# A change to a kernel

A Trainium2 kernel in raw Bass. Each change is traced through the code before it is run; then its result is given, and at the end why.

## The inputs

From the reference program:

~~~python
D_MODEL = 1024
BATCH = 1
SEQ = 256
DEPTH = 2
MIX_WIDTH = D_MODEL
N_MIXERS = 4
GROUP_WIDTH = MIX_WIDTH // N_MIXERS
N_GROUP_HEADS = 4
HEAD_DIM = GROUP_WIDTH // N_GROUP_HEADS
SHORT_CONV_WIDTH = 3
CHUNK = 128
IDX_HEADS = 4
IDX_DIM = 64
TOPK_MAX = 256
CONF_CONV_WIDTH = 31
Q_BLOCK = 128
ROPE_THETA = 10000.0
FFN_HIDDEN = -(-8 * D_MODEL // (3 * 256)) * 256
NORM_EPS = 1e-6
LN_EPS = 1e-5
NEG = -1e30
SPLIT_SIZES = (GROUP_WIDTH, GROUP_WIDTH, GROUP_WIDTH,
               GROUP_WIDTH, GROUP_WIDTH,
               GROUP_WIDTH, GROUP_WIDTH, GROUP_WIDTH,
               IDX_HEADS * IDX_DIM, IDX_DIM, IDX_HEADS,
               GROUP_WIDTH, GROUP_WIDTH)
IN_COLS = sum(SPLIT_SIZES)
DEPTH_2 = 1
GRID_W = 64
CTX_LEN = 256
D_MIX = D_MODEL
D_MLSTM = D_MIX // 2
MLSTM_HEADS = 4
MLSTM_DH = D_MLSTM // MLSTM_HEADS
QKV_BLOCK = 4
N_QKV_BLOCKS = D_MLSTM // QKV_BLOCK
CONV_K = 3
D_FOURIER = D_MIX - D_MLSTM
FOURIER_GROUPS = 4
D_IN_PROJ = 2 * D_MLSTM + D_FOURIER
def setup_inputs(seed=0):
    out = dict(first_inputs(seed))
    for name, value in second_inputs(seed + 1).items():
        if name != "x":
            out[name + "_2"] = value
    return out
def setup_inputs(seed=0):
    import zlib
    import numpy as np
    out = dict(_drawn_inputs(seed))
    spreads = {}
    factors = {'gmlp_ln_b': 3.81,
     'b_conf': 3.083,
     'g_post_ffn_2': 4.79,
     'mlstm_norm_w_2': 2.848,
     'b_router_group_2': 2.685,
     'b_router_expert_2': 5.661}
    for name, (base, spread) in spreads.items():
        noise = np.random.default_rng([zlib.crc32(name.encode()), seed]).standard_normal(out[name].shape)
        drawn = base * np.exp(spread * noise) if base else spread * noise
        out[name] = jnp.asarray(drawn.astype(out[name].dtype))
    for name, factor in factors.items():
        out[name] = (out[name] * factor).astype(out[name].dtype)
    return out
~~~

## The kernel

This version passes the check below. Parts that the changes do not touch are left out, as marked.

~~~python
from collections import deque
from contextlib import ExitStack
import numpy as np
import concourse.bass as bass
from concourse import mybir
F32, F32R, I32 = mybir.dt.float32, mybir.dt.float32r, mybir.dt.int32
ALU = mybir.AluOpType
ACT = mybir.ActivationFunctionType
AX = mybir.AxisListType
P = 128
T = 256
NT = T // P
D = 1024
KD = D // P
DEPTH = 2
# ... lines 16 to 33 left out
NE, EPG, NG = 16, 4, 4
DE = 512
CAP = 64
FIXED = 4
SORTED = NE - FIXED
OVER = 8
NCHUNK = NE + OVER
PASSES = [(0, 1), (2, 3), (6, 7), (4,), (8, 9), (5,), (10, 11), tuple(range(12, NE))] + [(c, c + 1) for c in range(NE, NCHUNK, 2)]
NPASS = len(PASSES)
MAIN = NPASS - OVER // 2
# ... lines 44 to 47 left out
HALVES = [(p, kind, h, e) for p in range(NPASS) for kind in range(3) for h in range(2) for e in range(len(PASSES[p]))]
EXTRA = 2
PLACES = EXTRA + 2 * RING
LENT_Y, LENT_A = (9,), (17, 18)
LENT = LENT_Y + LENT_A
LATE = (36, 37)
def homes():
    home, before, loads = {}, {}, {}
# ... lines 56 to 73 left out
HOME, BEFORE, LOADS = homes()
T_OFF, T_OVER = NE + OVER - FIXED, 2 * (NE + OVER - FIXED)
GRID_W, POS_BASE, ROPE_THETA = 64, 10000.0, 10000.0
# ... lines 77 to 87 left out
K_ID, K_COS, K_SIN = 0, P, P + 2 * HD
# ... lines 89 to 106 left out
N_SCRATCH = 13440
class Banks:
    def __init__(self):
        self.count, self.at = [0] * 8, {}
# ... lines 111 to 119 left out
    for bank, name in [
        (0, "tx1_00"), (1, "tx1_01"), (2, "tx1_10"), (3, "tx1_11"), (4, "vqi0"), (5, "vqi1"), (6, "kwi0"),
        (7, "kwi1"), (0, "da"), (1, "dg"), (2, "riT0"), (3, "riT1"), (4, "qk0"), (5, "qk1"), (2, "sc0a"),
        (0, "sc0b"), (3, "sc1a"), (6, "sc1b"), (7, "guv0"), (6, "guv1"), (1, "ab"), (4, "ac"), (5, "ah"),
        (2, "rqT0"), (3, "rqT1"), (6, "mix0"), (7, "mix1"), (4, "lg0a"), (2, "lg0b"), (5, "lg1a"), (6, "lg1b"), (7, "cvT"), (0, "ybT"),
        (0, "wo0"), (1, "wo1"), (2, "wo2"), (3, "wo3"), (4, "pT0"), (5, "pT1a"), (6, "pT1b"), (7, "cnT"),
# ... lines 126 to 197 left out
class Results:
    def __init__(self, filled, drained, plan, base):
        self.filled, self.drained, self.plan, self.base = filled, drained, plan, base
    def index(self, name, i):
        bank, n = self.plan.at[name]
        return bank, self.base[bank] + n + i
    def room(self, eng, name, i=0):
        bank, n = self.index(name, i)
        eng.wait_ge(self.drained[bank], n + 1)
    def done(self, ins, name):
        ins.then_inc(self.filled[self.plan.at[name][0]], 1)
    def ready(self, eng, name, i=0):
        bank, n = self.index(name, i)
        eng.wait_ge(self.filled[bank], n + 1)
    def moved(self, ins, name):
        ins.then_inc(self.drained[self.plan.at[name][0]], 1)
    def arrived(self, eng, name, i=0):
        bank, n = self.index(name, i)
        eng.wait_ge(self.drained[bank], n + 2)
# ... lines 217 to 231 left out
def build(nc, a, out):
    ctx = ExitStack()
    with ctx:
        placed = {}
        def sb(name, shape):
            placed[name] = -(-nc.sbuf_base // 32) * 32
            return ctx.enter_context(nc.sbuf_tensor(name, shape, F32))
        def rounded_place(name, of, at, *shape):
            return nc.alloc_sbuf_tensor_at(name, [P, *shape], F32R, offset=placed[of] + 4 * at)
        def sem(name):
            return ctx.enter_context(nc.semaphore(name))
        bank = [ctx.enter_context(nc.psum_tensor(f"bank{n}", [P, 512], F32)) for n in range(8)]
# ... lines 244 to 257 left out
        rstd = sb("rstd", [P, 8])
        half = sb("half", [P, 8])
# ... lines 260 to 334 left out
        gb = again.take(2, D)
# ... lines 336 to 357 left out
        count, start, key, order = again.take(NE), again.take(NE), again.take(SORTED), again.take(SORTED)
# ... lines 359 to 381 left out
        hidden_t = const[:, K_COS + DE:K_COS + 2 * DE].rearrange("p (j s) -> p j s", j=4)
# ... lines 383 to 385 left out
        tmp = Region(scratch, N_SCRATCH, ctx_at).take(4, 512)
# ... lines 387 to 392 left out
        squared = Region(scratch, N_SCRATCH, cb_at).take(NT, D)
# ... lines 394 to 433 left out
        ss_ready, rstd_ready, xn_ready = sem("ss_ready"), sem("rstd_ready"), sem("xn_ready")
# ... lines 435 to 446 left out
        x_ready, zeros_ready, pre_ready, act_ready = sem("x_ready"), sem("zeros_ready"), sem("pre_ready"), sem("act_ready")
# ... lines 448 to 453 left out
        half_in = [sem(f"half{n}_in") for n in range(PLACES + len(LENT) + len(LATE))]
        first_half = [sem(f"{w}_half_used") for w in ("gate", "up", "down")]
# ... lines 456 to 458 left out
        out_ready, out_stored = sem("out_ready"), sem("out_stored")
        block = ctx.enter_context(nc.Block())
        def layer_results(l):
            return Results(filled, drained, LAY, [l * n for n in LAY.count])
        M01, M23 = 32 * DEPTH, 16 * DEPTH
        sec = Results(filled, drained, SEC, [DEPTH * n for n in LAY.count])
        B1, B0 = NFB // 2, (NFB + 1) // 2
        @block.sync
        def _(sp):
# ... lines 468 to 470 left out
            for l in range(DEPTH):
# ... lines 472 to 476 left out
                def ada_part(b):
                    if b >= 2:
                        sp.wait_ge(ada_step, ADA_STEPS * l + 8 * (b - 1))
                    half = slice(2048 * (b % 2), 2048 * (b % 2 + 1))
                    if l == 0:
                        sp.dma_start(m[:, 0, half], a["w_ada"][b // 2, :, half]).then_inc(ada_in[b % 2], 16)
                    else:
                        for j in range(2):
                            sp.dma_start(m[:, b % 2, 2048 * j:2048 * (j + 1)],
                                         a["w_ada"][4 + b // 2 * 2 + j, :, half]).then_inc(ada_in[b % 2], 16)
# ... lines 487 to 539 left out
                if l == DEPTH - 1:
# ... lines 541 to 546 left out
            sp.wait_ge(ada_step, ADA_STEPS * DEPTH)
            for s in range(2):
                sp.dma_start(m[:, s, :], a["w_in_2"][s]).then_inc(m_in[s], 16)
            sp.wait_ge(block_used[1], B1 * DEPTH + 1)
            sp.dma_start(gfin, a["g_final"].partition_broadcast(P)).then_inc(pos_in, 16)
            sp.dma_start(pos.rearrange("p t d -> p (t d)"), a["pos"]).then_inc(pos_in, 16)
            sp.dma_start(gb.rearrange("p q d -> p (q d)"), a["g_post"].partition_broadcast(P)).then_inc(gains_in, 16)
            sp.wait_ge(drained[3], DEPTH * LAY.count[3] + 1)
# ... lines 555 to 563 left out
            def half_piece(expert, kind, h):
                at = slice(kind * 4096 + h * 2048, kind * 4096 + (h + 1) * 2048)
                return a["experts"][bass.ds(expert, 1), :, at].rearrange("a p n -> p (a n)")
            def load_half(q, expert):
                p, kind, h, e = HALVES[q]
# ... lines 569 to 572 left out
                if q in BEFORE:
                    used_p, used, used_h, _ = HALVES[BEFORE[q]]
                    if used_h == 0:
                        sp.wait_ge(first_half[used], used_p + 1)
                    else:
                        sec.ready(sp, (f"eG{used_p}", f"eU{used_p}", f"eD{used_p}1")[used])
                sp.dma_start(ring_half[HOME[q]], src).then_inc(half_in[HOME[q]], 16)
            def load_pass(p, experts):
                for q, (of, _, _, e) in enumerate(HALVES):
                    if of == p and q > LENT[-1]:
                        load_half(q, experts[e])
            def chosen_experts(p):
                return [sp.value_load(table_i[0:1, c - FIXED:c - FIXED + 1], min_val=0, max_val=NE - 1) for c in PASSES[p]]
            def load_first(*qs):
                for q in qs:
                    p, _, _, e = HALVES[q]
                    load_half(q, PASSES[p][e])
# ... lines 590 to 595 left out
            sp.wait_ge(x_ready, 4)
            load_first(*LENT_A)
            for p in range(FIXED // 2):
                load_pass(p, PASSES[p])
            sp.wait_ge(table_ready, 1)
            for p in range(FIXED // 2, MAIN):
                load_pass(p, chosen_experts(p))
            with sp.If(sp.value_load(table_i[0:1, T_OVER:T_OVER + 1], min_val=0, max_val=OVER) > 0):
# ... lines 604 to 612 stand in the diff
                for n, (lhsT, rhs) in enumerate(pairs):
                    ins = pe.matmul(out_, lhsT, rhs, start=first and n == 0, stop=last and n == len(pairs) - 1,
                                    skip_group_check=not (first and last))
                return ins
            def split_chain(out_, pairs, first=True, last=True):
                n = len(pairs)
                for i, ((xh, xl), (wh, wl)) in enumerate(pairs):
                    pe.matmul(out_, xh, wh, start=first and i == 0, stop=False, skip_group_check=True)
                    pe.matmul(out_, xh, wl, start=False, stop=False, skip_group_check=True)
                    ins = pe.matmul(out_, xl, wh, start=False, stop=last and i == n - 1, skip_group_check=True)
# ... lines 623 to 626 left out
            def modulation_sums(l, which):
# ... lines 628 to 631 left out
                for o in which:
# ... lines 633 to 635 left out
                    ins = pe.matmul(bank[5][:, col:col + P], acc[l][:, at:at + P], const[:, K_ONES:K_ONES + P],
# ... lines 637 to 640 left out
            for _ in range(10):
                pe.matmul(bank[7][:, 0:T], hT[:, 0, 0:P], hT[:, 0, :], start=True, stop=True)
            pe.wait_ge(ident_in, 16)
            for l in range(DEPTH):
                res = layer_results(l)
                def to(job):
                    return bank[LAY.at[job][0]]
                def transposes(name, ready):
                    for t in range(NT):
                        if l and name == "tx1":
                            modulation_sums(l - 1, range(12 + 4 * t, 16 + 4 * t))
                        if name == "tx2":
                            pe.wait_ge(tables_in, 16)
                            res.room(pe, "tx2_11")
                            unread(bank[7], (3, 2)[t])
# ... lines 656 to 663 left out
                def token_job(name, w, t):
# ... lines 665 to 667 left out
                    for k in range(KD):
                        n = min(P, (KD - k) * cols)
                        ins = pe.matmul(to(job)[:, 0:n], hT[:, k, t * P:(t + 1) * P], flat_w[:, k * cols:k * cols + n],
                                        start=k == 0, stop=k == KD - 1, skip_group_check=True)
# ... lines 672 to 683 left out
                def split_tokens(name, high, low, t):
                    wh, wl = split_view(high, low)
                    tok = slice(t * P, (t + 1) * P)
# ... lines 687 to 694 left out
                def whole_features(job, w, c0):
                    res.room(pe, job)
                    wk = w.rearrange("p (k n) -> p k n", k=KD)
                    for g in range(2):
                        at = slice(c0 + g * P, c0 + (g + 1) * P)
# ... lines 700 to 911 left out
            def to(job):
                return bank[SEC.at[job][0]]
# ... lines 914 to 1095 left out
            def rows_of_x(t):
# ... lines 1097 to 1099 left out
                pe.wait_ge(x_ready, 2 + t + 1)
# ... lines 1101 to 1107 left out
            def partial_logits(t):
# ... lines 1109 to 1111 left out
                for k in range(KD):
                    g = k % 4
                    ins = pe.matmul(to(f"rp{t}")[32 * g:32 * (g + 1), 0:P], w_all[:, k, :], xT[:, k, t * P:(t + 1) * P],
                                    start=k < 4, stop=k >= 4, skip_group_check=True)
# ... lines 1116 to 1123 left out
            unread(bank[6], 2)
# ... lines 1125 to 1130 left out
            unread(bank[4], 4)
# ... lines 1132 to 1136 left out
            sec.room(pe, "count")
            sec.done(chain(to("count")[:, 0:NE], [(ones, chosen[:, t, :]) for t in range(NT)]), "count")
# ... lines 1139 to 1155 left out
            def scatter(p, results=range(4), last=False):
                for n in results:
                    t, c = n // 2, n % 2
                    if p == 0:
                        sec.room(pe, f"ye{n}")
                    for part in range(2):
                        ins = pe.matmul(bank[n][:, :], choice_t[:, p % TURNS, t * P:(t + 1) * P],
                                        y2[:, part, c * 512:(c + 1) * 512], start=p == 0 and part == 0,
                                        stop=last and part == 1, skip_group_check=True)
                    if last:
                        sec.done(ins, f"ye{n}")
            def pieces_arrived(p, kind, h):
                for e in range(len(PASSES[p])):
                    q = HALVES.index((p, kind, h, e))
                    pe.wait_ge(half_in[HOME[q]], 16 * LOADS[q])
            def weights(p, kind, h, e):
                return ring_half[HOME[HALVES.index((p, kind, h, e))]]
            def parts(p):
                w = P // len(PASSES[p])
                return [(e, slice(e * w, (e + 1) * w)) for e in range(len(PASSES[p]))]
            def expert_product(p, kind, name):
                for h in range(2):
                    pieces_arrived(p, kind, h)
                    for k in range(4 * h, 4 * h + 4):
                        if p == 0 and kind == 0 and k % 2 == 0:
                            sec.arrived(pe, f"first{k // 2}")
                        for e, rows in parts(p):
                            ins = pe.matmul(to(name)[rows, :], xg[:, p % 2, k, rows],
                                            weights(p, kind, h, e)[:, (k - 4 * h) * 512:(k - 4 * h + 1) * 512],
                                            start=k == 0, stop=k == KD - 1, skip_group_check=True)
                    if h == 0:
# ... lines 1187 to 1206 stand in the diff
                    pe.wait_ge(sorted_ready, 1)
                for k in ks:
                    gather(f"eg{k}", k, 512, lambda t: choice_all[:, t, :])
            def expert_pass(p):
                if p >= FIXED // 2:
                    pe.wait_ge(xg_ready, sum(len(q) for q in PASSES[FIXED // 2:p + 1]))
# ... lines 1213 to 1216 left out
                if p:
                    sec.arrived(pe, f"eD{p - 1}1")
                    scatter(p - 1, (0, 1))
# ... lines 1220 to 1224 left out
                if p:
                    scatter(p - 1, (2, 3))
# ... lines 1227 to 1234 left out
            unread(bank[4], 2)
# ... lines 1236 to 1238 left out
            for p in range(MAIN):
                expert_pass(p)
            pe.wait_ge(table_ready, 1)
            with pe.If(pe.value_load(table_i[0:1, T_OVER:T_OVER + 1], min_val=0, max_val=OVER) > 0):
                pe.wait_ge(choice_ready, MAIN)
                transposed_choice(f"es{MAIN}", MAIN)
# ... lines 1245 to 1252 stand in the diff
                act.wait_ge(m_in[s], (M01, M01, M23)[s] + 16)
                if s == 0:
                    act.wait_ge(block_used[1], B1 * DEPTH + 1)
                for j in range(4):
                    at = slice(j * 1024, (j + 1) * 1024)
                    act.activation(high[:, at], m[:, s, at], ACT.Copy).then_inc(w2_hi, 1)
            act.wait_ge(half_ready, 1)
            for l in range(DEPTH):
                res = layer_results(l)
                def to(job):
                    return bank[LAY.at[job][0]]
                def copy(job, dst, src, func=ACT.Copy, last=True):
                    ins = act.activation(dst, src, func)
                    if last:
                        res.moved(ins, job)
                def squares(summed):
                    for t in range(NT):
                        summed(t)
                        act.activation(xn[:, t, :], x[:, t, :], ACT.Square, accum_out=ss[:, t:t + 1]).then_inc(ss_ready, 1)
                def rounded_in(dst, src, subs):
                    for n in subs:
                        at = slice(n * 1024, (n + 1) * 1024)
                        act.activation(dst[:, at], src[:, at], ACT.Copy).then_inc(in_hi, 1)
                if l == 0:
                    squares(lambda t: act.wait_ge(x_in[t], 16))
                else:
                    squares(lambda t: act.wait_ge(drained[2 * t + 1], l * LAY.count[2 * t + 1] + 1))
                for n in range(4):
                    t, b = n // 2, n % 2
                    part = (slice(None), slice(4 * b, 4 * b + 4), slice(t * P, (t + 1) * P))
# ... lines 1283 to 1302 left out
                def vqi_copy(t):
                    res.ready(act, f"vqi{t}")
                    copy(None, zi[:, t, 0:256], to(f"vqi{t}")[:, 256:512], last=False)
# ... lines 1306 to 1378 left out
                for b in range(NFB - 1):
# ... lines 1380 to 1386 left out
                    if l == DEPTH - 1 and b == 2:
                        act.wait_ge(ctx_in, 32)
                        for t in range(NT):
                            act.activation(ctx_junk[:, t, :], ctx_x[:, t, :], ACT.Square, accum_out=ss[:, 2 + t:3 + t])\
                                .then_inc(ss_ready, 1)
# ... lines 1392 to 1399 left out
            def to(job):
                return bank[SEC.at[job][0]]
# ... lines 1402 to 1404 left out
            for t in range(NT):
                layer_results(DEPTH - 1).arrived(act, f"y{2 * t + 1}")
                act.activation(junk[:, t, :], x[:, t, :], ACT.Square, accum_out=ss[:, t:t + 1]).then_inc(ss_ready, 1)
            for t in range(NT):
                act.wait_ge(x_ready, t + 1)
                act.wait_ge(ss_ready, 4 * DEPTH + 2 + t + 1)
                act.activation(junk[:, t, :], x[:, t, :], ACT.Square, accum_out=ss[:, t:t + 1]).then_inc(ss_ready, 1)
            act.wait_ge(ss_ready, 4 * DEPTH + 6)
            def modulated(name, dst, kind, row, high=None, pieces=range(4)):
# ... lines 1414 to 1416 left out
                for n in pieces:
# ... lines 1418 to 1422 left out
                    sec.moved(ins, f"{name}{n}")
# ... lines 1424 to 1437 left out
            for q in range(2):
                sec.ready(act, f"z{q}")
                sec.moved(act.activation(szT[:, 2 * q:2 * q + 2, :], to(f"z{q}")[:, :].rearrange("p (g t) -> p g t", g=2),
# ... lines 1441 to 1451 left out
            sec.moved(act.activation(gf[0:ROWS, :], to("gsum")[64:64 + ROWS, :], ACT.Copy), "gsum")
# ... lines 1453 to 1466 left out
            sec.moved(act.activation(emn, to("rT")[:, 4 * ROWS:6 * ROWS].rearrange("p (t r) -> p t r", t=NT), ACT.Exp,
# ... lines 1468 to 1470 left out
            for h in range(MH):
# ... lines 1472 to 1478 left out
                sec.moved(ins, f"rb{h}")
                if h == 1:
# ... lines 1481 to 1484 left out
                    for j in range(4):
                        act.activation(w_l[:, 3, j * D:(j + 1) * D], m[:, 1, j * D:(j + 1) * D], ACT.Copy).then_inc(wo_hi, 1)
            act.wait_ge(m_in[0], M01 + 32)
            for j in range(4):
                act.activation((wo_a, wo_b)[j // 2][:, j % 2, :], m[:, 0, j * D:(j + 1) * D], ACT.Copy).then_inc(wo_hi, 1)
            for p in range(2):
# ... lines 1491 to 1493 left out
                    ins = act.activation(hm[:, h, :], to(f"hT{p}")[:, g * T:(g + 1) * T], ACT.Identity,
                                         scale=prm2[:, C2_NORM + h:C2_NORM + h + 1])
                sec.moved(ins, f"hT{p}")
            for h in range(MH):
                act.wait_ge(y_ready, h + 1)
                act.activation(y_h[:, 4 + h, :], yT[:, h, :], ACT.Copy).then_inc(y_hi, 1)
            def result_squares(name, squares):
# ... lines 1501 to 1507 stand in the diff
            def row_squares(t):
                act.wait_ge(x_ready, 2 + t + 1)
                act.activation(squared[:, t, :], x[:, t, :], ACT.Square, accum_out=ss[:, t:t + 1]).then_inc(ss_ready, 1)
            def rounded_rows(t):
                act.wait_ge(rstd_ready, 4 * DEPTH + 8 + t + 1)
                act.activation(xn_h[:, t, :], x[:, t, :], ACT.Copy, scale=rstd[:, t:t + 1]).then_inc(xh_ready, 1)
# ... lines 1514 to 1525 left out
            def gathered(c):
# ... lines 1527 to 1531 left out
                sec.moved(ins, f"first{c}")
            def gathered_all(p):
                for k in GATHERED.get(p, ()):
                    sec.ready(act, f"eg{k}")
                    sec.moved(act.activation(xg_all[:, k, 0:PAIRS], to(f"eg{k}")[:, :], ACT.Identity, scale=modc[:, 3, k, 0:1],
                                             bias=modc[:, 2, k, 0:1]), f"eg{k}")
            def next_slots(p):
                w = P // len(PASSES[p])
                for e, c in enumerate(PASSES[p]):
# ... lines 1541 to 1544 left out
            def choices(name, p):
                sec.ready(act, name)
                sec.moved(act.activation(choice_t[:, p % TURNS, :].rearrange("p (t q) -> p t q", t=NT),
                                         to(name)[:, 0:2 * (P + 2 * WC)].rearrange("p (t c) -> p t c", t=NT)[:, :, 0:P], ACT.Copy),
                          name)
            def expert_pass(p):
                sec.ready(act, f"eG{p}")
                sec.moved(act.activation(hidden, to(f"eG{p}")[:, :], ACT.Silu), f"eG{p}")
                gathered_all(p)
                copy(f"eh{p}", hidden_t.rearrange("p j s -> p (j s)"), to(f"eh{p}")[:, :])
# ... lines 1555 to 1565 left out
                for c in range(2):
                    name = f"eD{p}{c}"
# ... lines 1568 to 1572 left out
            for p in range(MAIN):
                expert_pass(p)
            act.wait_ge(table_ready, 1)
            with act.If(act.value_load(table_i[0:1, T_OVER:T_OVER + 1], min_val=0, max_val=OVER) > 0):
                next_slots(MAIN)
                act.wait_ge(slot_ready, MAIN + 1)
                choices(f"es{MAIN}", MAIN)
                for p in range(MAIN, NPASS):
                    expert_pass(p)
            result_squares("ye", [xn2[:, n // 2, (n % 2) * 512:(n % 2 + 1) * 512] for n in range(4)])
        @block.vector
        def _(dve):
            dve.memset(half[:, :], -0.5).then_inc(half_ready, 1)
            dve.memset(hT[:, 0, :], 0.0).then_inc(warm_ready, 1)
            def rest_of_columns(s, high, subs=range(4)):
                for j in subs:
                    at = slice(j * 1024, (j + 1) * 1024)
                    dve.wait_ge(w2_hi, 4 * s + j + 1)
                    dve.tensor_tensor(w_l[:, s, at], m[:, s, at], f32(high[:, at]), ALU.subtract).then_inc(w2_lo, 1)
            def modulation(l):
                job, rows = layer_results(l), slice(0, 2 - l)
                got = bank[5][:, 0:2 * 2 * KD].rearrange("p (n k r) -> p n k r", n=2, k=KD)[:, :, :, rows]
# ... lines 1595 to 1599 left out
            for l in range(DEPTH):
# ... lines 1601 to 1604 left out
                def to(job):
                    return bank[LAY.at[job][0]]
                def col(c):
                    return prm[:, c:c + 1]
                def norm(n):
                    for t in range(NT):
                        dve.wait_ge(rstd_ready, 4 * l + 2 * n + t + 1)
                        dve.tensor_scalar(xn[:, t, :], x[:, t, :], rstd[:, t:t + 1], None, ALU.mult).then_inc(xn_ready, 1)
# ... lines 1613 to 1856 left out
                for b in range(NFB - 1):
# ... lines 1858 to 1869 left out
                    if l == DEPTH - 1 and b == 4:
                        for t in range(NT):
                            dve.wait_ge(rstd_ready, 4 * DEPTH + t + 1)
                            dve.tensor_scalar(ctx_x[:, t, :], ctx_x[:, t, :], rstd[:, 2 + t:3 + t], None, ALU.mult).then_inc(xn_ready, 1)
# ... lines 1874 to 1886 left out
            def to(job):
                return bank[SEC.at[job][0]]
# ... lines 1889 to 1891 left out
            def normed(count, src, dst, o):
                for t in range(NT):
                    dve.wait_ge(rstd_ready, 4 * DEPTH + count + t + 1)
                    dve.tensor_scalar(dst[:, t, :], src[:, t, :], rstd[:, o + t:o + t + 1], None, ALU.mult).then_inc(xn_ready, 1)
            modulation(1)
            dve.wait_ge(pos_in, 32)
            for t in range(NT):
                dve.wait_ge(rstd_ready, 4 * DEPTH + 2 + t + 1)
                S.then(dve.scalar_tensor_tensor(x[:, t, :], x[:, t, :], rstd[:, t:t + 1], gfin, ALU.mult, ALU.mult))
                dve.tensor_tensor(x[:, t, :], x[:, t, :], pos[:, t, :], ALU.add).then_inc(x_ready, 1)
            dve.wait_ge(x_ready, 2)
# ... lines 1903 to 1942 left out
            def scan(dst, src, op, start):
                S.did(dve.tensor_tensor_scan(dst[0:MH, :], src[0:MH, :], src[0:MH, :], start, op, ALU.bypass))
                b = slice(32, 32 + MH)
# ... lines 1946 to 1953 left out
            for p in range(2):
                dve.wait_ge(odd_ready, p + 1)
                rows, sums = yT[:, 4 + 2 * p:6 + 2 * p, :], to(f"fy{p}")[:, :].rearrange("p (g t) -> p g t", g=2)
                even, odd = sums[:, :, 1:FREQ - 1], f_odd[:, 2 * p:2 * p + 2, 1:FREQ - 1]
                dve.tensor_copy(rows[:, :, 0:FREQ:FREQ - 1], sums[:, :, 0:FREQ:FREQ - 1])
                dve.tensor_tensor(rows[:, :, 1:FREQ - 1], even, odd, ALU.add)
                sec.moved(dve.tensor_tensor(rows[:, :, T - 1:FREQ - 1:-1], even, odd, ALU.subtract), f"fy{p}")
            def weigh(h):
                dve.wait_ge(e_masked, 4 * h + 4)
                for d in range(2):
                    for n, job in enumerate((f"qk{h}a", f"qk{h}b")):
# ... lines 1965 to 1969 left out
                        if d == 1:
                            sec.moved(ins, job)
                        elif n == 1:
                            ins.then_inc(s_ready, 1)
            def combine(h):
                for d in range(2):
# ... lines 1976 to 1987 left out
                    sec.moved(ins, job)
# ... lines 1989 to 2001 left out
            for n in range(8):
                t, h = n // MH, n % MH
                part = h_rows[:, t, h * DH:(h + 1) * DH]
                ins = dve.tensor_scalar(part, part, bag[:, n, 0:1], rstd[:, n:n + 1], ALU.subtract, ALU.mult)
            ins.then_inc(hn_ready, 1)
            for h in range(MH):
                sec.arrived(dve, f"hT{h // 2}")
                S.then(dve.scalar_tensor_tensor(hm[:, h, :], actT[:, h, CTX:S2], prm2[:, C2_SKIP + h:C2_SKIP + h + 1], hm[:, h, :],
                                                ALU.mult, ALU.add))
                dve.tensor_tensor(yT[:, h, :], hm[:, h, :], szT[:, h, :], ALU.mult).then_inc(y_ready, 1)
                if h % 2:
# ... lines 2013 to 2030 stand in the diff
                S.did(dve.tensor_copy(pick_w[:, i, WC:WC + P], ident))
            for at in (0, P + WC):
                S.did(dve.tensor_scalar(pick_w[:, :, at:at + WC], ident[:, 0:PICKS * WC].rearrange("p (i c) -> p i c", i=PICKS), 0.0, None,
                                        ALU.mult))
            for i in range(PAIRS // P):
                S.did(dve.tensor_scalar(iota[:, i * P:(i + 1) * P], const[:, K_SLOT:K_SLOT + P], float(P * i), None, ALU.add))
            dve.wait_ge(router_in, 32)
            dve.wait_ge(out_half, 1)
            S.did(dve.memset(w_all[:, :, NG + NE:], 0.0))
            S.did(dve.tensor_reduce(w_sel, ident.rearrange("p (g c) -> p c g", g=4), AX.X, ALU.add))
            rank = const[:, K_RANK:K_RANK + EPG]
            S.then(dve.tensor_tensor(ties, rank.unsqueeze(1).to_broadcast([P, EPG, EPG]), rank.unsqueeze(2).to_broadcast([P, EPG, EPG]),
                                     ALU.is_gt))
            S.then(dve.tensor_scalar(ties, ties, -float(np.finfo(np.float32).tiny), None, ALU.mult))
# ... lines 2045 to 2051 stand in the diff
            rest_of_rows_of_x(0)
            copy("t2_11", xT[:, 4:8, P:2 * P], to("t2_11")[:, :].rearrange("p (k q) -> p k q", k=4))
            sec.arrived(dve, "rc")
            for t in range(NT):
                dve.wait_ge(rstd_ready, 4 * DEPTH + 8 + t + 1)
                sec.ready(dve, f"rt{t}")
                sec.moved(dve.scalar_tensor_tensor(logit[:, t].rearrange("p s e -> p (s e)"), to(f"rt{t}")[:, 0:NG + NE],
                                                   rstd[:, t:t + 1], b_all, ALU.mult, ALU.add), f"rt{t}")
# ... lines 2060 to 2080 left out
            sec.moved(dve.scalar_tensor_tensor(place_e, to("rank")[:, 0:2 * NE].rearrange("p (t e) -> p t e", t=NT), 1.0,
# ... lines 2082 to 2086 left out
            def slots(p, place):
                w = P // len(PASSES[p])
                for e, c in enumerate(PASSES[p]):
# ... lines 2090 to 2093 left out
            def weights(p):
                n, c = len(PASSES[p]), PASSES[p][0]
                for t in range(NT):
                    for part, src in enumerate((f32(comb_h[:, :, :]), comb_l)):
                        at = (1 - t) * (P + WC) + part
                        ins = dve.tensor_copy(pick_w[:, p % PICKS, at:at + 2 * n - 1:2], src[:, t, c:c + n])
                return ins
            def choose(p):
                slots(p, place)
                weights(p).then_inc(choice_ready, 1)
            def slot_weights(name, p):
                sec.ready(dve, name)
                w = P // len(PASSES[p])
                for e in range(len(PASSES[p])):
                    rows = slice(e * w, (e + 1) * w)
                    ins = dve.tensor_reduce(slot_w[rows, p % TURNS:p % TURNS + 1],
                                            to(name)[rows, P:P + 2 * WC].rearrange("p (t e n) -> p t e n", t=NT, e=4)[:, :, e, :],
                                            AX.XY, ALU.add)
                ins.then_inc(slot_ready, 1)
            def expert_hidden(p):
                sec.arrived(dve, f"eG{p}")
                sec.ready(dve, f"eU{p}")
                sec.moved(dve.tensor_tensor(hidden, hidden, to(f"eU{p}")[:, :], ALU.mult), f"eU{p}")
            def expert_rows(p):
                for c in range(2):
                    name = f"eD{p}{c}"
                    dve.wait_ge(y_rounded, 2 * p + c + 1)
                    at = slice(c * 512, (c + 1) * 512)
                    sec.moved(dve.scalar_tensor_tensor(y2[:, 1, at], to(name)[:, :], slot_w[:, p % TURNS:p % TURNS + 1],
                                                       f32(y2[:, 0, at]), ALU.mult, ALU.subtract), name)
            def expert_pass(p):
                if p + 2 < NPASS:
# ... lines 2126 to 2132 left out
            fixed = slice(0, FIXED)
# ... lines 2134 to 2143 left out
            weights(1).then_inc(first_weights, 1)
            sec.ready(dve, "count")
            sec.moved(dve.tensor_copy(count, to("count")[:, 0:NE]), "count")
            sec.arrived(dve, "count")
            S.then(dve.tensor_tensor_scan(start, count, count, 0.0, ALU.add, ALU.bypass))
            S.then(dve.tensor_tensor(start, start, count, ALU.subtract))
# ... lines 2150 to 2161 left out
            cand = slice(FIXED, NE)
            steps = const[:, K_SLOT:K_SLOT + NE]
            by_size = masked.rearrange("p t d e -> p (t d e)")[:, 0:SORTED * SORTED].rearrange("p (d e) -> p d e", d=SORTED)
            S.then(dve.scalar_tensor_tensor(key, count[:, cand], float(NE), const[:, K_RANK + FIXED:K_RANK + NE], ALU.mult, ALU.add))
# ... lines 2166 to 2171 left out
            S.then(dve.tensor_scalar(over_x, count, CAP + 0.5, None, ALU.is_gt))
            S.then(dve.memset(over_1, 0.0))
            S.then(dve.scalar_tensor_tensor(over_1[:, cand], order, 2.5, over_x[:, cand], ALU.is_lt, ALU.mult))
            S.then(dve.scalar_tensor_tensor(over_x, count, 2 * CAP + 0.5, over_x, ALU.is_gt, ALU.add))
            S.then(dve.scalar_tensor_tensor(over_x, count, 3 * CAP + 0.5, over_x, ALU.is_gt, ALU.add))
            S.then(dve.tensor_tensor(over_x, over_x, over_1, ALU.subtract))
            S.then(dve.tensor_scalar(small, count[:, cand], CAP / 2 + 0.5, None, ALU.is_gt))
# ... lines 2179 to 2192 left out
            def picked(dst, rows, values):
                n = rows.shape[1]
                part = masked[:, 0, 0:n, :]
                S.then(dve.tensor_tensor(part, rows, values.unsqueeze(1).to_broadcast([P, n, NE]), ALU.mult))
                S.then(dve.tensor_reduce(dst, part, AX.X, ALU.add))
            main_w, over_s = which[:, 0:SORTED, :], slice(SORTED, SORTED + OVER)
            for rows, at in ((main_w, slice(0, SORTED)), (over_w, over_s)):
                picked(table[:, at], rows, const[:, K_RANK:K_RANK + NE])
# ... lines 2201 to 2213 left out
            def picked_both(at, rows, values):
                n = rows.shape[1]
                for t in range(NT):
                    last = S.did(dve.tensor_tensor(masked[:, t, 0:n, :], rows, values[:, t, :].unsqueeze(1).to_broadcast([P, n, NE]),
                                                   ALU.mult))
                S.need(last)
# ... lines 2220 to 2226 left out
            split_weights(slice(FIXED, NCHUNK))
            choose(2)
            expert_rows(0)
            for p in range(1, MAIN):
                expert_pass(p)
            with dve.If(dve.value_load(table_i[0:1, T_OVER:T_OVER + 1], min_val=0, max_val=OVER) > 0):
# ... lines 2233 to 2239 stand in the diff
                pool.sem_inc(drained[n], 1)
            pool.sem_inc(block_used[1], 1)
            pool.wait_ge(half_ready, 1)
            def root(S, dst, src, n, scale, eps, ready):
                v = ms[:, dst:dst + n]
                settle(pool, passed)
# ... lines 2246 to 2249 left out
                pool.tensor_tensor(rstd[:, dst:dst + n], v, half[:, 0:n], ALU.pow).then_inc(ready, 1)
            def row_roots(S, count, o=0):
                for t in range(NT):
                    pool.wait_ge(ss_ready, count + t + 1)
                    root(S, o + t, ss[:, o + t:o + t + 1], 1, 1.0 / D, EPS, rstd_ready)
            for l in range(DEPTH):
# ... lines 2256 to 2285 left out
            S = Steps(pool, pool_step, DEPTH * POOL_STEPS)
            N = 4 * DEPTH
# ... lines 2288 to 2290 left out
            pool.wait_ge(x_ready, 2)
# ... lines 2292 to 2302 left out
            def rest_of_out(n):
                s, j = 1 - n // 4, n % 4
                high = w_l[:, 3, j * D:(j + 1) * D] if s else (wo_a, wo_b)[j // 2][:, j % 2, :]
                pool.wait_ge(wo_hi, n + 2)
                at = slice(j * D, (j + 1) * D)
# ... lines 2308 to 2323 left out
            def result_root(count):
                for t in range(NT):
                    pool.wait_ge(ss_ready, N + count + 2 * t + 2)
# ... lines 2327 to 2333 left out
def constants():
# ... lines 2335 to 2356 left out
    rows = T // GRID_W
# ... lines 2358 to 2424 left out
~~~

## The check

Each version is built for the chip and then run in the instruction-level simulator with its race detector on. The run must end, and the outputs must be finite and agree with the reference within bounds. A version can fail by a data race, a semaphore race, a deadlock, NaN or inf, wrong values, a read of memory that it has not written, or a refusal by the build. The simulator fills memory that was never written with NaN and refuses most reads of bytes that still belong to an earlier tile.

## Change 1, to the kernel above

~~~diff
--- before.py
+++ after.py
@@ -604,9 +604,11 @@
                 for p in range(MAIN, NPASS):
                     load_pass(p, chosen_experts(p))
             for t in range(NT):
-                sp.wait_ge(out_ready, 2 * t + 2)
-                sp.dma_start(out[t * P:(t + 1) * P, :], x[:, t, :]).then_inc(out_stored, 16)
-            sp.wait_ge(out_stored, 16 * NT)
+                for c in range(2):
+                    half = slice(c * 512, (c + 1) * 512)
+                    sp.wait_ge(out_ready, 2 * t + c + 1)
+                    sp.dma_start(out[t * P:(t + 1) * P, half], x[:, t, half]).then_inc(out_stored, 16)
+            sp.wait_ge(out_stored, 16 * 2 * NT)
         @block.tensor
         def _(pe):
             def chain(out_, pairs, first=True, last=True):
@@ -1187,20 +1189,35 @@
                         ins.then_inc(first_half[kind], 1)
                 sec.done(ins, name)
             def expert_down(p):
-                for h in range(2):
-                    pieces_arrived(p, 2, h)
+                pieces_arrived(p, 2, 0)
+                for c in range(2):
+                    sec.room(pe, f"eD{p}{c}")
+                    for j in (0, 1):
+                        for e, rows in parts(p):
+                            ins = pe.matmul(to(f"eD{p}{c}")[rows, :], hidden_t[:, j, rows],
+                                            weights(p, 2, 0, e)[:, j * D + c * 512:j * D + (c + 1) * 512],
+                                            start=j == 0, stop=False, skip_group_check=True)
+                ins.then_inc(first_half[2], 1)
+                if p == MAIN - 1:
+                    for e, rows in parts(p):
+                        q = HALVES.index((p, 2, 1, e))
+                        pe.wait_ge(half_in[HOME[q]], 16 * LOADS[q])
+                        for c in range(2):
+                            for j in (2, 3):
+                                ins = pe.matmul(to(f"eD{p}{c}")[rows, :], hidden_t[:, j, rows],
+                                                weights(p, 2, 1, e)[:, (j - 2) * D + c * 512:(j - 2) * D + (c + 1) * 512],
+                                                start=False, stop=j == 3, skip_group_check=True)
+                            if e == len(PASSES[p]) - 1:
+                                sec.done(ins, f"eD{p}{c}")
+                else:
+                    pieces_arrived(p, 2, 1)
                     for c in range(2):
-                        if h == 0:
-                            sec.room(pe, f"eD{p}{c}")
-                        for j in (2 * h, 2 * h + 1):
+                        for j in (2, 3):
                             for e, rows in parts(p):
                                 ins = pe.matmul(to(f"eD{p}{c}")[rows, :], hidden_t[:, j, rows],
-                                                weights(p, 2, h, e)[:, (j - 2 * h) * D + c * 512:(j - 2 * h) * D + (c + 1) * 512],
-                                                start=j == 0, stop=j == 3, skip_group_check=True)
-                        if h:
-                            sec.done(ins, f"eD{p}{c}")
-                    if h == 0:
-                        ins.then_inc(first_half[2], 1)
+                                                weights(p, 2, 1, e)[:, (j - 2) * D + c * 512:(j - 2) * D + (c + 1) * 512],
+                                                start=False, stop=j == 3, skip_group_check=True)
+                        sec.done(ins, f"eD{p}{c}")
             def gathered(p):
                 ks = GATHERED.get(p, ())
                 if len(ks):
@@ -1245,8 +1262,10 @@
                 for p in range(MAIN, NPASS):
                     expert_pass(p)
                 sec.arrived(pe, f"eD{NPASS - 1}1")
+            sec.arrived(pe, f"eD{MAIN - 1}0")
+            scatter(NPASS - 1, (0,), last=True)
             sec.arrived(pe, f"eD{MAIN - 1}1")
-            scatter(NPASS - 1, last=True)
+            scatter(NPASS - 1, (1, 2, 3), last=True)
         @block.scalar
         def _(act):
             def rounded_columns(s, high):
@@ -1501,7 +1520,7 @@
                 for n in range(4):
                     sec.ready(act, f"{name}{n}")
                     act.activation(squares[n], bank[n][:, :], ACT.Square, accum_out=ss[:, n:n + 1]).then_inc(ss_ready, 1)
-            result_squares("wo", [tmp[:, n, :] for n in range(4)])
+            result_squares("wo", [squared[:, n // 2, (n % 2) * 512:(n % 2 + 1) * 512] for n in range(4)])
             def of_rows(t, b):
                 copy(f"t2_{t}{b}", xT[:, 4 * b:4 * b + 4, t * P:(t + 1) * P],
                      to(f"t2_{t}{b}")[:, :].rearrange("p (k q) -> p k q", k=4))
@@ -2013,18 +2032,18 @@
                     for g in (h - 1, h):
                         dve.wait_ge(y_hi, g + 1)
                         dve.tensor_tensor(y_l[:, g, :], yT[:, g, :], f32(y_h[:, 4 + g, :]), ALU.subtract).then_inc(y_lo, 1)
-            def gated_add(name, count, q, done):
+            def gated_add(name, squares, count, q, done):
                 halves = [slice(c * 512, (c + 1) * 512) for c in range(2)]
+                for n in range(4):
+                    dve.wait_ge(ss_ready, 4 * DEPTH + squares + n + 1)
+                    sec.moved(dve.tensor_tensor(tmp[:, n, :], bank[n][:, :], gb[:, q, halves[n % 2]], ALU.mult), f"{name}{n}")
                 for t in range(NT):
                     dve.wait_ge(rstd_ready, 4 * DEPTH + count + t + 1)
                     for c in range(2):
                         n = 2 * t + c
-                        sec.moved(dve.scalar_tensor_tensor(tmp[:, n, :], bank[n][:, :], rstd[:, t:t + 1], gb[:, q, halves[c]],
-                                                           ALU.mult, ALU.mult), f"{name}{n}")
-                    for c in range(2):
-                        n = 2 * t + c
                         sec.arrived(dve, f"{name}{n}")
-                        ins = dve.tensor_tensor(x[:, t, halves[c]], x[:, t, halves[c]], tmp[:, n, :], ALU.add)
+                        ins = dve.scalar_tensor_tensor(x[:, t, halves[c]], tmp[:, n, :], rstd[:, t:t + 1], x[:, t, halves[c]],
+                                                       ALU.mult, ALU.add)
                         if done is out_ready or c:
                             ins.then_inc(done, 1)
             for i in range(PICKS):
@@ -2045,7 +2064,7 @@
             S.then(dve.tensor_tensor(w_all[:, :, 0:NG + NE], w_rt, modc[:, 3, :, 0:1].to_broadcast([P, KD, NG + NE]), ALU.mult))
             sec.ready(dve, "rc")
             sec.moved(dve.tensor_tensor(b_all, to("rc")[:, 0:NG + NE], b_rt, ALU.add), "rc")
-            gated_add("wo", 6, 0, x_ready)
+            gated_add("wo", 6, 6, 0, x_ready)
             def rest_of_rows_of_x(t):
                 dve.wait_ge(xh_ready, t + 1)
                 S.did(dve.scalar_tensor_tensor(xn_l[:, t, :], x[:, t, :], rstd[:, t:t + 1], f32(xn_h[:, t, :]), ALU.mult, ALU.subtract))
@@ -2233,7 +2252,7 @@
                 slot_weights(f"es{MAIN}", MAIN)
                 for p in range(MAIN, NPASS):
                     expert_pass(p)
-            gated_add("ye", 10, 1, out_ready)
+            gated_add("ye", 12, 10, 1, out_ready)
         @block.gpsimd
         def _(pool):
             for n in range(8):
~~~

### Trace

1. The hunks in order.
 - Sync: the output leaves in four half-row DMAs. Touches `out_ready`, `out_stored`, `x`.
 - Tensor, `expert_down`: the two halves are unrolled. For `p == MAIN - 1` the expert loop is outermost, with one wait per expert. Touches the `eD` banks, `half_in`, `first_half[2]`.
 - Tensor, tail: `scatter(NPASS - 1, (0,), last=True)` now goes behind `eD{MAIN-1}0` only.
 - Scalar: the squares of "wo" go to `squared` instead of `tmp`.
 - Vector, `gated_add`: the gain product is taken out of banks 0 to 3 after `ss_ready`, and `rstd` is applied in the final add. The calls gain 6 and 12.

2. Output DMAs. For `done is out_ready` the add increments on every `c`, so `out_ready` runs 1, 2, 3, 4. The waits `2 * t + c + 1` are 1, 2, 3, 4, each matching the add that wrote `x[:, t, half]`. Four DMAs of 16 give 64, and the last wait is `16 * 2 * NT` = 64. Shapes are [128, 512] on both sides. Only the full total of `out_stored` is waited for, so sharing the semaphore is harmless. The name `half` becomes local to the sync function; `ada_part` already binds its own. Correct.

3. `expert_down`, ordinary pass. In p=0, `parts` gives rows 0:64 and 64:128. Half 0 runs c=0 with j=0,1, then c=1 with j=0,1, then increments `first_half[2]`, as the old h=0 trip did. Half 1 uses weight offsets `(j - 2) * D + c * 512`, `start=False`, `stop=j == 3`, then `done`. The old h=1 trip used the same operands in the same order. Unchanged.

4. `expert_down`, p = MAIN - 1. `PASSES` has 8 + 4 = 12 entries, so MAIN = 8 and p = 7 holds chunks 12 to 15, with w = 32. Half 0 starts each 32-row quadrant with `start=j == 0`. Does a start clear another expert's bits? The Trainium skill's PSUM page gives the zero region as the bank times the quadrants written, and each expert owns one quadrant. In half 1 no matmul starts, so all of them add: e=0 does c=0 j=2,3 then c=1 j=2,3, and so on to e=3.

5. When is `done` signalled there? At e=3: for c=0 after its j=3, for c=1 after its j=3. Every matmul of e=0..2 was issued before, and the tensor engine page says matmuls complete in program order. `eD70` and `eD71` each get one increment, in the old order. ACT can read `eD70` while PE writes the last two products of `eD71`; those overlapped before as well, and they are separate named results whose banks must differ for the half 0 products of both to coexist.

6. Waits for weights. `16 * LOADS[q]` on `half_in[HOME[q]]` is the body of `pieces_arrived`, one e at a time, ahead of that e's reads. A refill of such a place waits with `sec.ready(sp, ... f"eD{used_p}1")`, which follows all of the e's reads. Half 0 refills wait on `first_half[2]`, incremented after the last half 0 matmul. Loads are issued independently of the new order, so no cycle forms.

7. Early scatter, overflow not taken. `ye0` is t=0, c=0, so it reads `y2[:, part, 0:512]`. `arrived(eD70)` is the drain increment of the DVE write `y2[:, 1, at]`, which itself waited for `y_rounded` of the ACT write of `y2[:, 0, at]`. Both parts of column half 0 are thus finished. Results 1, 2, 3 need half 1 or follow it, and come after `arrived(eD71)`. Nothing printed later rewrites y2.

8. Which `choice_t` slot? `(NPASS - 1) % TURNS` = 11 % TURNS must equal 7 % TURNS, as the old tail also needed when the branch is skipped; `TURNS` is left out. The ACT write of that slot precedes its `eD70` work if `choices` for pass 7 stands before it in ACT order; lines 1555 to 1565 are left out. With the branch taken, `sec.arrived(pe, f"eD{NPASS - 1}1")` comes first and covers everything.

9. Does the early `ye0` let ACT begin too soon? ACT reaches `result_squares` after its own last pass, then reads bank 0 and writes `xn2[:, 0, 0:512]`, possibly while DVE still does `eD71` (its own bank, `y2`, `slot_w`). PE writes bank 1 only after `eD71`. Old squares also ran beside the scatter's reads of `y2`, so `xn2` and `y2` had to be disjoint already.

10. `ss_ready` totals. Layers give 4*DEPTH and the context 2, then two y squares and two more after `x_ready`: 4*DEPTH + 6, as `act.wait_ge(ss_ready, 4 * DEPTH + 6)` confirms. "wo" makes 7..10, and `squares=6` waits 7, 8, 9, 10. `row_squares` makes 11, 12. "ye" makes 13..16, and `squares=12` waits 13..16. The `rstd_ready` counts 6 and 10 are unchanged.

11. Bank conflict between ACT and DVE? DVE reads `bank[n]` after ACT's square of n completed, while ACT goes on to n+1, another bank. `moved` follows both reads, so the earlier drain cannot expose a bank still being read.

12. The DVE data path. tmp[n] = bank × gb; `sec.arrived(dve, ...)` after the product's own `moved` orders the same-engine read. Then (tmp × rstd) + x equals the old formula up to rounding. Operands: first op, one PSUM and one SBUF tensor; second, two SBUF tensors from partition 0 and a [P,1] scalar. Legal. `x_ready` increments on c=1 only, as before.

13. `tmp` is now written by DVE after "wo" n is ready, the same time ACT used to write it. For "ye", tmp[0] can be written while PE does `ye1`. The old one was written while PE did `ye2` and `ye3`, which read both halves of `y2` and the t=1 part of `choice_t`; only the t=0 part of `choice_t` is newly exposed.

14. `squared` for "wo". It lies at `cb_at`, with 2048 words. Formerly its first write came after `x_ready` 3, when all wo products were done, since ACT's own squares had waited for each. Now squared[0] is written after `wo0`, while PE may still read `y_h`, `y_l`, `wo_b`, `w_l` for wo1..3. Does any of these lie there? The region lines are left out. Against `tmp`: old `row_squares(0)` ran beside DVE's use of tmp[2] and tmp[3], so those two are clear of squared[0]. Reuse by `row_squares` is same-engine, behind `x_ready`.

15. Every count and order that is printed closes. The riskiest new access is the ACT write of `squared` during the wo products; the line that orders it with its own result is `sec.ready(act, f"{name}{n}")`, and its placement against the y and wo operands cannot be read here. Should it overlap them, a data race would come first. The forecast is a pass.

Verdict before the run: it passes the check (chance of passing: 75 in 100).

### Result

The version passed the check. It also gave the right result on a Trainium2 chip.

## Why change 1 passed

A near version failed with a data race:

~~~text
PsumBankConflict: PSUM bank conflict (core 0): Activation READ(bank0) and the earlier DVE READ(bank0) both use PSUM bank 0, partitions 0-31, and nothing orders them: the earlier instruction is DVE instruction #1002 and engine Activation is only synchronized with DVE instructions through #985.
Prior Instruction I-8547 : DVE TensorTensor wait:S[filled0]>=19 out=[dt.float32@scratch_set+6160:[[13440, 128], [1, 512]]] in=[dt.float32@bank0_set:[[512, 128], [1, 512]], dt.float32@scratch_set:[[13440, 128], [1, 512]]] op=AluOpType.mult  update:S[drained0]++1
[cut]
~~~

From that version to this one:

~~~diff
--- before.py
+++ after.py
@@ -2033,8 +2033,8 @@
                         dve.wait_ge(y_hi, g + 1)
                         dve.tensor_tensor(y_l[:, g, :], yT[:, g, :], f32(y_h[:, 4 + g, :]), ALU.subtract).then_inc(y_lo, 1)
-            def gated_add(name, count, q, done):
+            def gated_add(name, squares, count, q, done):
                 halves = [slice(c * 512, (c + 1) * 512) for c in range(2)]
                 for n in range(4):
-                    sec.ready(dve, f"{name}{n}")
+                    dve.wait_ge(ss_ready, 4 * DEPTH + squares + n + 1)
                     sec.moved(dve.tensor_tensor(tmp[:, n, :], bank[n][:, :], gb[:, q, halves[n % 2]], ALU.mult), f"{name}{n}")
                 for t in range(NT):
@@ -2065,5 +2065,5 @@
             sec.ready(dve, "rc")
             sec.moved(dve.tensor_tensor(b_all, to("rc")[:, 0:NG + NE], b_rt, ALU.add), "rc")
-            gated_add("wo", 6, 0, x_ready)
+            gated_add("wo", 6, 6, 0, x_ready)
             def rest_of_rows_of_x(t):
                 dve.wait_ge(xh_ready, t + 1)
@@ -2253,5 +2253,5 @@
                 for p in range(MAIN, NPASS):
                     expert_pass(p)
-            gated_add("ye", 10, 1, out_ready)
+            gated_add("ye", 12, 10, 1, out_ready)
         @block.gpsimd
         def _(pool):
~~~

The easiest place to break is `gated_add`. In the kernel before the change, DVE read `bank[n]` only after `rstd_ready`. That root is made from the square sums of both column halves, so Activation's reads were over. The change moves the gain product ahead of that wait.

The new guard is `dve.wait_ge(ss_ready, 4 * DEPTH + squares + n + 1)`. Activation's Square of the same `bank[n]` makes that increment. Earlier squares bring `ss_ready` to 4 * DEPTH + 6, so "wo" gives 7 to 10 and `squares=6` waits for exactly those. Two row squares follow, then "ye" gives 13 to 16 and `squares=12` matches.

The near version waited with `sec.ready(dve, f"{name}{n}")`, the same `filled` count that Activation waits for. The message shows the result: a DVE multiply of bank0 with `wait:S[filled0]>=19` and an Activation read of bank0, with nothing ordering them. The pair is likely product 0 of "wo" and its Square: the multiply's second input starts at offset 0 of scratch, which can be `gb[:, 0]` but not `gb[:, 1]`, the row that "ye" reads.

The rule is in both the message and the Trainium skill's PSUM page: two engines on one bank and quadrant collide, reads against reads included. The near version on a chip is not run.

The trace in hindsight. The forecast was right. Steps 10 and 11 decided it: `ss_ready` 7 to 10 and 13 to 16 match the waits, so DVE reads each bank after Activation's square of it. Steps 8 and 14 rested on left-out lines: `TURNS`, the place of `choices`, and where `squared` lies. Step 14 cleared `squared[0]` only against `tmp[2]` and `tmp[3]`; the early `tmp[0]` was left open. The pass settles these doubts for the simulator: no race was reported there. The chip run shows a right result but does not test each order.

To carry over. When a PSUM read moves ahead of a later-stage wait, check that its new wait counts the other engine's read of that bank and not only the matmul that filled it, and recount the shared semaphore for every call.
